# A change to a kernel

A Trainium2 kernel in Tile. Each change is traced through the code before it is run; then its result is given, and at the end why.

## The inputs

From the reference program:

~~~python
D_MODEL = 1024
BATCH = 1
SEQ = 256
DEPTH = 2
D_MIX = D_MODEL
SB_WIDTH = D_MIX // 2
CONV_WIDTH = D_MIX - SB_WIDTH
SB_HEAD_DIM = 64
SB_HEADS = SB_WIDTH // SB_HEAD_DIM
CONV_K = 3
Q_BLOCK = 128
D_FF = 7 * D_MODEL // 2
N_EXPERTS = 8
TOP_K = 2
D_PLE = 256
N_DENSE = (DEPTH + 1) // 2
N_MOE = DEPTH // 2
D_IN_PROJ = 3 * SB_WIDTH + 3 * CONV_WIDTH
EPS = 1e-6
kernel_name = "hybrid_stickbreak_shortconv_moe_ple"
_drawn_inputs = setup_inputs
def setup_inputs(seed: int = 0) -> dict:
    key = jax.random.key(seed)
    ks = jax.random.split(key, 24)
    def nrm(k, shape, scale):
        return jax.random.normal(k, shape, jnp.float32) * scale
    def gain(k, shape):
        return 1.0 + 0.02 * jax.random.normal(k, shape, jnp.float32)
    return {
        "x": nrm(ks[0], (BATCH, SEQ, D_MODEL), 1.0),
        "p": nrm(ks[1], (DEPTH, BATCH, SEQ, D_PLE), 1.0),
        "mix_norm_g": gain(ks[2], (DEPTH, D_MODEL)),
        "w_in": nrm(ks[3], (DEPTH, D_MODEL, D_IN_PROJ), D_MODEL ** -0.5),
        "q_norm_g": gain(ks[4], (DEPTH, SB_HEAD_DIM)),
        "k_norm_g": gain(ks[5], (DEPTH, SB_HEAD_DIM)),
        "conv_w": nrm(ks[6], (DEPTH, CONV_K, CONV_WIDTH), CONV_K ** -0.5),
        "conv_b": nrm(ks[7], (DEPTH, CONV_WIDTH), 0.02),
        "attn_out_g": gain(ks[8], (DEPTH, SB_WIDTH)),
        "conv_out_g": gain(ks[9], (DEPTH, CONV_WIDTH)),
        "w_o": nrm(ks[10], (DEPTH, D_MIX, D_MODEL), D_MIX ** -0.5),
        "ffn_norm_g": gain(ks[11], (DEPTH, D_MODEL)),
        "dense_w1": nrm(ks[12], (N_DENSE, D_MODEL, D_FF), D_MODEL ** -0.5),
        "dense_w3": nrm(ks[13], (N_DENSE, D_MODEL, D_FF), D_MODEL ** -0.5),
        "dense_w2": nrm(ks[14], (N_DENSE, D_FF, D_MODEL), D_FF ** -0.5),
        "router_w": nrm(ks[15], (N_MOE, D_MODEL, N_EXPERTS), D_MODEL ** -0.5),
        "moe_w1": nrm(ks[16], (N_MOE, N_EXPERTS, D_MODEL, D_FF), D_MODEL ** -0.5),
        "moe_w3": nrm(ks[17], (N_MOE, N_EXPERTS, D_MODEL, D_FF), D_MODEL ** -0.5),
        "moe_w2": nrm(ks[18], (N_MOE, N_EXPERTS, D_FF, D_MODEL), D_FF ** -0.5),
        "ple_norm_g": gain(ks[19], (DEPTH, D_MODEL)),
        "ple_gate_w": nrm(ks[20], (DEPTH, D_MODEL, D_MODEL), D_MODEL ** -0.5),
        "ple_proj_w": nrm(ks[21], (DEPTH, D_PLE, D_MODEL), D_PLE ** -0.5),
    }
def setup_inputs(seed=0):
    import zlib
    import numpy as np
    out = dict(_drawn_inputs(seed))
    spreads = {}
    factors = {'q_norm_g': 3.925,
     'k_norm_g': 7.594,
     'attn_out_g': 2.98,
     'conv_out_g': 2.71,
     'ple_norm_g': 29.512,
     'ffn_norm_g': 3.111}
    for name, (base, spread) in spreads.items():
        noise = np.random.default_rng([zlib.crc32(name.encode()), seed]).standard_normal(out[name].shape)
        drawn = base * np.exp(spread * noise) if base else spread * noise
        out[name] = __import__('jax').numpy.asarray(drawn.astype(out[name].dtype))
    for name, factor in factors.items():
        out[name] = (out[name] * factor).astype(out[name].dtype)
    return out
~~~

## The kernel

This version passes the check below. Parts that the changes do not touch are left out, as marked.

~~~python
from contextlib import ExitStack
import concourse.bass as bass
import concourse.tile as tile
from concourse import mybir
from concourse._compat import with_exitstack
F32 = mybir.dt.float32
BF16 = mybir.dt.bfloat16
F32R = mybir.dt.float32r
I32 = mybir.dt.int32
AF = mybir.ActivationFunctionType
ALU = mybir.AluOpType
AX = mybir.AxisListType
PSUM = bass.MemoryType.PSUM
P = 128
D = 1024
S = 256
# ... lines 17 to 22 stand in the diff
PART = 1024
NPART = 5
LOADS = (9, 14)
EMB = 2
EPS = 1e-6
G_MIX, G_FFN, G_PLE = 0, 16, 32
G_ATT, G_CONV = 48, 56
C_W, C_B = 64, 88
G_Q, G_K = 96, 98
ROUTER = 100
NPAR = 164
C_ID, C_LT, C_IOTA, C_E = 0, 128, 256, 384
NCONST = 448
@with_exitstack
def trunk(ctx: ExitStack, tc: tile.TileContext, a, out):
# ... lines 38 to 41 left out
    rawp = pool("rawp", 14)
    wp = pool("wp", NPART)
    xp = pool("xp", 1)
    small = pool("small", 2)
    junkp = pool("junkp", 1)
    acc = pool("acc", 4, space=PSUM)
    mm = pool("mm", 2, space=PSUM)
    tp = pool("tp", 2, space=PSUM)
    tc.keep_in_program_order(nc.scalar.preload_act_table_set("natural_log_exp_and_others"))
    par = const.tile([P, NPAR], F32, name="par")
    nc.sync.dma_start(par, a["par"])
    cst = const.tile([P, NCONST], F32, name="cst")
    ident = cst[:, C_ID:C_ID + P]
    lt = cst[:, C_LT:C_LT + P]
    iota = cst[:, C_IOTA:C_IOTA + P]
    elow = cst[:, C_E:C_E + 64].rearrange("p (e f) -> p e f", f=NE)
    mhalf = const.tile([P, 8], F32, name="mhalf")
# ... lines 59 to 64 stand in the diff
    nc.vector.scalar_tensor_tensor(gqk, par[:, G_Q:G_Q + 2], 0.125, par[:, G_K:G_K + 2],
                                   op0=ALU.mult, op1=ALU.mult)
    h = [state.tile([P, D], F32, name=f"h{t}") for t in range(NT)]
    def load(src, w=2048, n=1):
        raw = rawp.tile([P, w], F32, tag="raw", name="raw")
        for i in range(n):
            cs = slice(i * w // n, (i + 1) * w // n)
            nc.sync.dma_start(raw[:, cs], src[:, cs])
        return raw
    def split(raw, w=PART, pieces=1, eng=nc.vector):
        wh = wp.tile([P, w], F32R, tag="wh", name="wh")
        wl = wp.tile([P, w], F32R, tag="wl", name="wl")
        n = w // pieces
        for i in range(pieces):
            cs = slice(i * n, (i + 1) * n)
            nc.scalar.copy(wh[:, cs], raw[:, cs])
            eng.tensor_sub(wl[:, cs], raw[:, cs], wh[:, cs].bitcast(F32))
        return wh, wl
# ... lines 83 to 85 left out
    for l in range(2):
        plan += [(a["w_in"][l, j, hf], 512 if j < 3 else S) for j in range(6) for hf in range(2)]
        plan += [(a["w_o"][l, n, i], 512) for i in range(2) for n in range(2)]
        for e in range(1 if l == 0 else NE):
            up = [a[n] if l == 0 else a[n][e] for n in (("d_w1", "d_w3") if l == 0 else ("m_w1", "m_w3"))]
            dn = a["d_w2"] if l == 0 else a["m_w2"][e]
            plan += [[(w[b, hf], 512) for w in up for hf in range(2)] + [(dn[b, hf], D) for hf in range(2)]
                     + (emb(l) if (l, e, b) in ((0, 0, NB - 2), (1, NE - 1, EMB - 1)) else [])
                     for b in range(NB)]
        plan += [(a["w_g"][l, n, hf], 512) for n in range(2) for hf in range(2)]
# ... lines 96 to 113 left out
    def loads(upto):
        for i in range(len(ready), min(upto, len(parts))):
            (src, n), c = parts[i]
            if i not in raws:
                w = src.shape[-1]
                raw = load(src, w, 2 if i < 4 else 1)
                for j in range(-(-w // PART)):
                    raws[i + j] = raw[:, j * PART:min(w, (j + 1) * PART)]
    def prepare(upto, eng=nc.vector):
        loads(upto)
        while len(ready) < min(upto, len(parts)):
            i = len(ready)
            n = parts[i][0][1]
            raw = raws.pop(i)
            ready.append([x.rearrange("p (k n) -> p k n", n=n) for x in split(raw, raw.shape[-1], pieces[0], eng)])
    def weights(src=None, n=None, once=False, keep=0):
        if src is not None:
            width = src.shape[-1]
            raw = load(src, width)
# ... lines 133 to 144 left out
        def at(k):
            c = k // kp
            if once and c not in seen:
                seen.add(c)
# ... lines 149 to 152 left out
    def mm3(ps, lh, ll, rh, rl, start, stop):
        nc.tensor.matmul(ps, ll, rh, start=start, stop=False)
        nc.tensor.matmul(ps, lh, rl, start=False, stop=False)
        nc.tensor.matmul(ps, lh, rh, start=False, stop=stop)
    def rstd(dst, ss, n):
        ms = small.tile(list(ss.shape), F32, tag="ms", name="ms")
        nc.vector.tensor_scalar(ms, ss, 1.0 / n, EPS, op0=ALU.mult, op1=ALU.add)
        nc.gpsimd.tensor_tensor(dst, ms, mhalf[:, 0:ss.shape[-1]], op=ALU.pow)
    class TokenRstd:
        def __init__(self, src=None):
            self.src = src or h
            self.ss = small.tile([P, 2, NT], F32, tag="ss", name="ss")
            self.r = None
        def part(self, n):
            for t in range(NT):
                junk = junkp.tile([P, 512], BF16, tag="junk", name="junk")
                nc.scalar.activation(junk, self.src[t][:, n * 512:(n + 1) * 512], AF.Square,
                                     accum_out=self.ss[:, n, t:t + 1])
        def done(self):
            nc.vector.tensor_add(self.ss[:, 0, :], self.ss[:, 0, :], self.ss[:, 1, :])
            self.r = small.tile([P, NT], F32, tag="r", name="r")
            rstd(self.r, self.ss[:, 0, :], D)
    def scaled_split(dh, dl, src, g):
# ... lines 176 to 183 stand in the diff
            self.h, self.l = x_tiles(raw)
            self.rs = TokenRstd(self.src)
        def step(self, k):
            pts = []
            for kk, (pl, tag) in enumerate(((tp, "t"), self.other)):
                pts.append(pl.tile([P, 512], F32, tag=tag, name="pt"))
                for t in range(NT):
                    nc.tensor.transpose(pts[kk][:, t * P:(t + 1) * P],
                                        self.src[t][:, (k + kk) * P:(k + kk + 1) * P], ident)
            for kk in range(2):
                scaled_split(self.h[:, k + kk, :], self.l[:, k + kk, :], pts[kk][:, 0:S],
                             par[:, self.g0 + k + kk:self.g0 + k + kk + 1])
        def rest(self):
            self.step(4)
            self.step(6)
# ... lines 199 to 201 left out
            self.rs.part(0)
            self.rs.part(1)
            self.rs.done()
    def run(chunks, between=()):
        between = dict(between)
        for i, c in enumerate(chunks):
            c()
            for f in between.get(i, ()):
                f()
    def gemm_tokens(xh, xl, k0s, pss, done, srcs=None, first=False, final=False):
        chunks = []
        held = {}
        def chunk(i, t, ks=range(4)):
            if t == 0 and 0 in ks:
                held[i] = weights(*((srcs[i], 512) if srcs is not None else ()))
            if i == 0 and t == 0 and 0 in ks:
                held["ps"] = pss()
            ts = slice(t * P, (t + 1) * P)
            for k in ks:
                kk = k0s[i] + k
                mm3(held["ps"][t], xh[:, kk, ts], xl[:, kk, ts], *held[i](k),
                    start=(i == 0 and k == 0), stop=(i == len(k0s) - 1 and k == 3))
            if i == len(k0s) - 1 and 3 in ks:
                done(t, held["ps"][t])
        def halves(i, t):
            if i == 0:
                held["c"] = [held["ps"][t], *pss(1)]
            for c in range(2):
                cs = slice(c * S, (c + 1) * S)
                ps = held["c"][c][:, 0:S]
                for k in range(4):
                    kk = k0s[i] + k
# ... lines 234 to 251 left out
    def mixer(l, xt, after):
        with tc.tile_pool(name="att", bufs=2) as ap, tc.tile_pool(name="att1", bufs=1) as a1:
            if l == 0:
                xh, xl = x_tiles()
                rs = TokenRstd()
                xsq = rawp.tile([P, KD, S], F32, tag="raw", name="xsq")
                raw = rawp.tile([P, 4, 512], F32, tag="raw", name="raw")
                xr = rawp.tile([P, KD, S], F32, tag="raw", name="xr")
                ready.extend([wp.tile([P, 2, 512], F32R, tag=n, name=n) for n in ("wh", "wl")] for _ in range(2))
# ... lines 261 to 265 left out
                for k in range(KD):
                    scaled_split(xh[:, k, :], xl[:, k, :], xr[:, k, :], par[:, G_MIX + k:G_MIX + k + 1])
                    if k < 4:
                        wh, wl = [x[:, k % 2, :] for x in ready[k // 2]]
# ... lines 270 to 275 left out
            else:
                xh, xl, rs = xt.h, xt.l, xt.rs
            qk = rawp.tile([P, 2, 4, S], F32, tag="raw", name="qk")
# ... lines 279 to 282 left out
                    t = rawp.tile([P, 2, 1024], F32, tag="raw", name="vg")
# ... lines 284 to 286 left out
            qn = rawp.tile([P, 2 * NT, 512], F32, tag="raw", name="qn")
            def tokens_in():
# ... lines 289 to 291 left out
                rs.r = small.tile([P, NT], F32, tag="r", name="r")
# ... lines 293 to 295 left out
                gt = rawp.tile([P, P], F32, tag="raw", name="gt")
# ... lines 297 to 302 left out
            def qkv_done(j):
                def done(t, ps):
                    rt = rs.r[:, t:t + 1]
                    if j == 2:
                        nc.scalar.activation(v_g()[0][:, t, :], ps, AF.Identity, scale=rt)
                        return
                    n = qn[:, j * NT + t, :]
                    nc.scalar.activation(n, ps, AF.Square, scale=rt)
                    s8 = small.tile([P, NH], F32, tag="s8", name="s8")
                    nc.vector.reduce_sum(s8, n.rearrange("p (a d) -> p a d", d=DH), axis=AX.X)
                    r8 = small.tile([P, NH], F32, tag="r8", name="r8")
                    rstd(r8, s8, DH)
                    nc.vector.tensor_scalar(r8, r8, rt, None, op0=ALU.mult)
                    nc.vector.tensor_mul(n.rearrange("p (a d) -> p a d", d=DH),
                                         ps.rearrange("p (a d) -> p a d", d=DH),
                                         r8.rearrange("p (a o) -> p a o", o=1).broadcast_to([P, NH, DH]))
                return done
            def head_T(j, t):
                def go():
                    pt = tp.tile([P, 512], F32, tag="t", name="pt")
# ... lines 323 to 356 left out
                z = acc.tile([P, 512], F32, tag="acc", name="z")
# ... lines 358 to 376 left out
                later = acc.tile([P, 512], F32, tag="acc", name="later")
# ... lines 378 to 401 left out
            def conv_chunk(j, c):
                if c % 2 == 0:
                    held["w"] = weights()
                ps = mm.tile([P, 512], F32, tag="mm", name="pu")
                ms = slice(c % 2 * P, (c % 2 + 1) * P)
                for k in range(KD):
                    wh, wl = held["w"](k)
# ... lines 409 to 467 left out
            def out_done(i, n):
                def done(t, ps):
                    def add():
                        hn = h[t][:, n * 512:(n + 1) * 512]
                        nc.vector.scalar_tensor_tensor(hn, ps, rm[i][:, t:t + 1], hn, op0=ALU.mult, op1=ALU.add)
                    if rm[i] is None:
                        wait.append(add)
                    else:
                        add()
                return done
            part = lambda i, n: gemm_tokens(mh, ml, (i * 4,), banks("po"), out_done(i, n))
# ... lines 479 to 490 left out
    def hidden_T(m, fp):
        pt = tp.tile([P, 512], F32, tag="t", name="pt")
        for c in range(4):
            nc.tensor.transpose(pt[:, c * P:(c + 1) * P], m[:, c * P:(c + 1) * P], ident)
        th = fp.tile([P, 4, P], F32R, tag="th", name="th")
        tl = fp.tile([P, 4, P], F32R, tag="tl", name="tl")
        pv = pt.rearrange("p (c q) -> p c q", q=P)
        nc.scalar.copy(th, pv)
        nc.vector.tensor_sub(tl, pv, th.bitcast(F32))
        return th, tl
    def dense(l, xt, fill, nxt):
        with tc.tile_pool(name="ffn", bufs=4) as fp:
            xh, xl = xt.h, xt.l
            accs = [[None] * 2 for _ in range(NT)]
            def down_part(b, hf, hts, w, n, t):
                if accs[t][n] is None:
                    accs[t][n] = acc.tile([P, 512], F32, tag="acc", name="y")
                th, tl = hts[t]
# ... lines 509 to 519 left out
            for b in range(NB):
# ... lines 521 to 525 left out
                def up_done(t, ps):
                    ms[t] = fp.tile([P, 512], F32, tag="m", name="m", bufs=2)
                    nc.vector.scalar_tensor_tensor(ms[t], ps, xt.rs.r[:, t:t + 1], ss[t],
                                                   op0=ALU.mult, op1=ALU.mult)
                c1 = gemm_tokens(xh, xl, (0, 4), banks("p1", mm, "mm"), gate_done)
                c3 = gemm_tokens(xh, xl, (0, 4), banks("p3", mm, "mm"), up_done)
# ... lines 532 to 534 left out
                elif b == 1:
                    between[0] = [lambda ms=first: prev.extend(hidden_T(ms[t], fp) for t in range(NT))]
                run(c1 + c3, between)
# ... lines 538 to 541 left out
                hts = [hidden_T(ms[0], fp)]
                down(b - 1, 1, prev)
                if b == NB - 1:
                    fill[0]()
                hts.append(hidden_T(ms[1], fp))
# ... lines 547 to 551 left out
            for n in range(2):
                for t in range(NT):
                    for hf in range(2):
                        down_part(NB - 1, hf, prev, w[hf], n, t)
                    if n == 1:
                        if x is None:
                            x = nxt()
                        x.step(t * 2)
                for t in range(NT):
                    hn = h[t][:, n * 512:(n + 1) * 512]
# ... lines 562 to 568 stand in the diff
                self.x[n] = rawp.tile([P, 2, NT, 512], F32R, tag="raw", name="hx")
        def part(self, n, t):
# ... lines 571 to 588 stand in the diff
                                 par[:, G_FFN + l * 8:G_FFN + l * 8 + 8]
                                 .rearrange("p (k o) -> p k o", o=1).broadcast_to([P, KD, NE]))
            self.bits = const.tile([P, 2, P], BF16, tag="bits", name="bits")
            nc.vector.tensor_copy(self.bits[:, 0, :], lt)
            nc.vector.tensor_copy(self.bits[:, 1, :], onesr.bitcast(F32))
        def half(self, n, t):
            pt = tp.tile([P, 4, P], F32, tag="t", name="pt")
            for k in range(4):
                nc.tensor.transpose(pt[:, k, :], h[t][:, (n * 4 + k) * P:(n * 4 + k + 1) * P], ident)
            ts = slice(t * P, (t + 1) * P)
            if t == 0:
                nc.scalar.copy(self.hT[:, n * 4:n * 4 + 4, ts], pt)
            else:
                nc.vector.tensor_copy(self.hT[:, n * 4:n * 4 + 4, ts], pt)
        def step(self, k):
            self.half(0, k // 2)
        def logits(self, n, t):
            for k in range(n * 4, n * 4 + 4):
                nc.tensor.matmul(self.lg[t][:, 0:NE], self.hT[:, k, t * P:(t + 1) * P], self.rg[:, k, :],
                                 start=(k == 0), stop=(k == KD - 1))
        def choose(self, mp, rp):
            self.mp, self.rp = mp, rp
            sh4 = [P, NT, NE, NE]
            lg = rp.tile([P, NT, NE], F32, tag="lg", name="lg")
            nc.scalar.copy(lg[:, 0, :], self.lg[0][:, 0:NE])
            nc.vector.tensor_copy(lg[:, 1, :], self.lg[1][:, 0:NE])
            own = lg.rearrange("p t (e o) -> p t e o", o=1).broadcast_to(sh4)
            oth = lg.rearrange("p t (o f) -> p t o f", o=1).broadcast_to(sh4)
            big = rp.tile(sh4, F32, tag="big", name="big")
            eq = rp.tile(sh4, F32, tag="eq", name="eq")
# ... lines 619 to 624 left out
            rank = rp.tile([P, NT, NE], F32, tag="rank", name="rank")
            nc.vector.reduce_sum(rank, big, axis=AX.X)
            sel = mp.tile([P, NT, NE], F32, tag="sel", name="sel")
            selb = rp.tile([P, NT, NE], BF16, tag="selb", name="selb")
            nc.vector.tensor_single_scalar(selb, rank, 1.5, op=ALU.is_lt)
            nc.vector.tensor_single_scalar(sel, rank, 1.5, op=ALU.is_lt)
            pp = tp.tile([P, 512], F32, tag="t", name="ppos")
            ltb, oneb = self.bits[:, 0, :], self.bits[:, 1, :]
            nc.tensor.matmul(pp[:, 0:8], ltb, selb[:, 0, :], start=True, stop=True)
            nc.tensor.matmul(pp[:, 8:16], ltb, selb[:, 1, :], start=True, stop=False)
            nc.tensor.matmul(pp[:, 8:16], oneb, selb[:, 0, :], start=False, stop=True)
            nc.tensor.matmul(pp[:, 16:24], oneb, selb[:, 0, :], start=True, stop=False)
            nc.tensor.matmul(pp[:, 16:24], oneb, selb[:, 1, :], start=False, stop=True)
            pos = mp.tile([P, NT, NE], F32, tag="pos", name="pos")
            nc.vector.tensor_copy(pos.rearrange("p t e -> p (t e)"), pp[:, 0:16])
            self.sel, self.pos, self.lgs, self.cnts = sel, pos, lg, pp
        def counts(self):
            cmax = self.rp.tile([P, 1], F32, tag="cmax", name="cmax")
# ... lines 643 to 653 stand in the diff
            gate = mp.tile([P, NT, NE], F32, tag="gate", name="gate")
            nc.vector.tensor_sub(gate, lg, bc(top))
            nc.scalar.activation(gate, gate, AF.Exp)
            nc.vector.tensor_mul(gate, gate, self.sel)
            den = rp.tile([P, NT], F32, tag="den", name="den")
            nc.vector.reduce_sum(den, gate, axis=AX.X)
            nc.vector.reciprocal(den, den)
            nc.vector.tensor_mul(gate, gate, bc(den))
            self.gate = gate
# ... lines 663 to 676 stand in the diff
                    pt = pl.tile([P, 512], F32, tag=tag, name="pg")
                pts.append(pt[:, 0:w] if apart else pt[:, kk * S:kk * S + w])
                i = 0
                for t in range(NT):
                    for src in self.parts.block(k + kk, t):
                        nc.tensor.matmul(pts[kk], src,
                                         self.sl[:, t, :, :].rearrange("p i s -> p (i s)"),
                                         start=(i == 0), stop=(i == 2 * NT - 1))
# ... lines 685 to 731 stand in the diff
                    mm3(ys[n], th[:, hf * 2 + c, :], tl[:, hf * 2 + c, :],
                        *[x[:, n * 512:(n + 1) * 512] for x in w(c)],
                        start=(b == 0 and hf == 0 and c == 0), stop=(b == NB - 1 and hf == 1 and c == 1))
        return [lambda: chunk(0), lambda: chunk(1)]
# ... lines 736 to 742 stand in the diff
    def combine(hin, hout, y, slT, gcol, n, pl=tp, tag="t", late=None):
        ns = slice(n * 512, (n + 1) * 512)
        for t in range(NT):
            pc = pl.tile([P, 512], F32, tag=tag, name="pc")
            nc.tensor.matmul(pc, slT[:, t * P:(t + 1) * P], y[1][:, ns], start=True, stop=False)
            nc.tensor.matmul(pc, slT[:, t * P:(t + 1) * P], y[0][:, ns], start=False, stop=True)
            add = (lambda t=t, pc=pc: nc.vector.scalar_tensor_tensor(
                hout[t][:, ns], pc, gcol(t), hin[t][:, ns], op0=ALU.mult, op1=ALU.add))
            if late is None:
                add()
            else:
                late.append(add)
# ... lines 755 to 760 stand in the diff
        def route(self):
            mp, rt = self.mp, self.rt
            n = len(ready)
            rt.logits(0, 0)
            rt.logits(0, 1)
            rt.rs.part(0)
            prepare(n + 1)
            rt.half(1, 0)
# ... lines 769 to 782 stand in the diff
            rt.gates()
            return g
        def main(self, first, fill):
            mp, rt = self.mp, self.rt
            col = lambda e: slice(e, e + 1)
            g = {0: first}
            sT = {}
            ys = {e: [] for e in range(NE)}
            yp = {e: [] for e in range(NE)}
            ht = None
            split = None
            def back(e, n, **where):
# ... lines 795 to 823 stand in the diff
                    if more:
                        if b == 4:
                            g[e // 2 + 1] = self.pair(e // 2 + 1, split)
                        elif b > 4:
                            g[e // 2 + 1].step((b - 5) * 4)
# ... lines 829 to 835 stand in the diff
                            for f in fill:
                                f()
# ... lines 838 to 843 stand in the diff
                for c in range(2):
                    mm3(ys[e][n], ht[0][:, hf * 2 + c, :], ht[1][:, hf * 2 + c, :],
                        *[x[:, n * 512:(n + 1) * 512] for x in w(c)], start=False, stop=(hf == 1 and c == 1))
            w = weights()
            down(w, 0, 0)
            down(w, 0, 1)
            w = weights()
            prepare(used[0] + 1)
            for n in range(2):
                down(w, 1, n)
                y_split(ys[e], yp[e], n)
            prepare(used[0] + 2, nc.gpsimd)
            late = []
            back(e, 0)
            back(e, 1, pl=acc, tag="acc", late=late)
# ... lines 859 to 887 stand in the diff
                st["pp"] = rawp.tile([P, NT, D], F32, tag="raw", name="pp")
# ... lines 889 to 895 stand in the diff
            nc.scalar.copy(st["pp"][:, t, ns], ps)
        return [lambda t=t, n=n: go(t, n) for t in range(NT) for n in range(2)], lambda: st["pp"]
    def gated_embedding(l, pp, xt, p2, nxt=None, src=None):
        def done(n):
            def f(t, ps, part=range(2)):
                for c in part:
                    cs = slice(n * 512 + c * S, n * 512 + (c + 1) * S)
                    sg = p2.tile([P, S], F32, tag="sm"[c], name="sg")
                    src_ = ps[c] if isinstance(ps, list) else ps[:, c * S:(c + 1) * S]
                    nc.scalar.activation(sg, src_, AF.Sigmoid, scale=xt.rs.r[:, t:t + 1])
                    nc.vector.tensor_mul(sg, sg, pp()[:, t, cs])
                    if l == 0:
                        nc.vector.tensor_add(h[t][:, cs], h[t][:, cs], sg)
                    else:
                        nc.vector.tensor_add(sg, sg, xt.src[t][:, cs])
                        nc.sync.dma_start(out[t][:, cs], sg)
            return f
        c = []
        for n in range(2):
            c += gemm_tokens(xt.h, xt.l, (0, 4), banks("pgate"), done(n),
# ... lines 916 to 918 left out
        if nxt is not None:
            def make():
                res["x"] = nxt()
                res["x"].step(0)
            between[6] = [make, lambda: res["x"].step(2)]
        run(c, between)
        return res.get("x")
    with tc.manual_schedule(engines={mybir.EngineType.PE}):
        ffn = mixer(0, None, lambda: Transposed(G_FFN, (acc, "acc")))
        prep, pp = embedding()
        xt = dense(0, ffn, prep, lambda: Transposed(G_PLE, raw=True))
# ... lines 930 to 939 stand in the diff
                xt = Transposed(G_PLE + 8, src=moe.out)
                xt.step(0)
                xt.step(2)
                for f in late:
                    f()
                gated_embedding(1, pp, xt, mp, None, src)
            with tc.manual_schedule(engines={mybir.EngineType.Activation, mybir.EngineType.DVE}):
                loads(len(ready) + 2 * LOADS[0])
                late = moe.main(moe.route(), prep)
# ... lines 949 to 955 stand in the diff
                last(pp, a["w_g"][1])
def _layout(inp):
    import numpy as np
    f = {k: np.asarray(v) for k, v in inp.items()}
    c = np.ascontiguousarray
    def rows(w, kb, nb):
        lead = w.shape[:-2]
# ... lines 963 to 967 left out
    def down(w):
        lead = w.shape[:-2]
        w = w.reshape(*lead, NB, 2, 2, P, D)
        i = len(lead)
        return c(w.transpose(*range(i), i, i + 1, i + 3, i + 2, i + 4).reshape(*lead, NB, 2, P, 2 * D))
# ... lines 973 to 975 left out
    par = np.empty((P, NPAR), np.float32)
    col = lambda g, n: g.reshape(2, n, P).transpose(2, 0, 1).reshape(P, 2 * n)
    par[:, G_MIX:G_MIX + 16] = col(f["mix_norm_g"], 8)
    par[:, G_FFN:G_FFN + 16] = col(f["ffn_norm_g"], 8)
    par[:, G_PLE:G_PLE + 16] = col(f["ple_norm_g"], 8)
    par[:, G_ATT:G_ATT + 8] = col(f["attn_out_g"], 4)
    par[:, G_CONV:G_CONV + 8] = col(f["conv_out_g"], 4)
    par[:, C_W:C_W + 24] = f["conv_w"].reshape(2, 3, 4, P).transpose(3, 0, 1, 2).reshape(P, 24)
    par[:, C_B:C_B + 8] = col(f["conv_b"], 4)
    par[:, G_Q:G_Q + 2] = np.concatenate([f["q_norm_g"], f["q_norm_g"]], 1).T
    par[:, G_K:G_K + 2] = np.concatenate([f["k_norm_g"], f["k_norm_g"]], 1).T
    par[:, ROUTER:ROUTER + 64] = f["router_w"][0].reshape(8, P, NE).transpose(1, 0, 2).reshape(P, 64)
# ... lines 988 to 1025 left out
~~~

## The check

Each version is built for the chip and then run in the instruction-level simulator with its race detector on. The run must end, and the outputs must be finite and agree with the reference within bounds. A version can fail by a data race, a semaphore race, a deadlock, NaN or inf, wrong values, a read of memory that it has not written, or a refusal by the build. The simulator fills memory that was never written with NaN and refuses most reads of bytes that still belong to an earlier tile. Tile gives a tile its slot at its first write; tiles of one tag take their slots in the order in which the code first writes them, while other ready work may be reordered; a deadlock over slots is found when the kernel is built.

## Change 1, to the kernel above

~~~diff
--- before.py
+++ after.py
@@ -17,6 +17,7 @@
 NT = S // P
 KD = D // P
 NE = 8
+CAP = 96
 NH = 8
 DH = 64
 NB = 7
@@ -59,6 +60,7 @@
     nc.vector.memset(mhalf, -0.5)
     gtr = const.tile([P, P], F32R, name="gtr")
     onesr = const.tile([P, P], F32R, name="onesr")
+    late_const = {}
     one1 = const.tile([P, 1], F32, name="one1")
     nc.vector.memset(one1, 1.0)
     gqk = const.tile([P, 2], F32, name="gqk")
@@ -176,8 +178,10 @@
         nc.scalar.activation(dh, src, AF.Identity, scale=g)
         nc.vector.scalar_tensor_tensor(dl, src, g, dh.bitcast(F32), op0=ALU.mult, op1=ALU.subtract)
     def x_tiles(raw=False):
-        return [rawp.tile([P, KD, S], F32R, tag="raw", name=n) if raw else xp.tile([P, KD, S], F32R, tag=n, name=n)
-                for n in ("xh", "xl")]
+        if raw:
+            return [rawp.tile([P, KD, S], F32R, tag="raw", name=n) for n in ("xh", "xl")]
+        x = xp.tile([P, 2, KD, S], F32R, tag="x", name="x")
+        return [x[:, 0], x[:, 1]]
     class Transposed:
         def __init__(self, g0, other=(mm, "mm"), raw=False, src=None):
             self.g0, self.other, self.src = g0, other, src or h
@@ -562,7 +566,8 @@
                     nc.vector.tensor_add(hn, hn, accs[t][n])
             return x
     class Parts:
-        def __init__(self):
+        def __init__(self, r):
+            self.r = r
             self.x = {}
         def half(self, n):
             if n not in self.x:
@@ -571,18 +576,17 @@
             self.half(n)
             hh, hl = self.x[n][:, 0, t, :], self.x[n][:, 1, t, :]
             hn = h[t][:, n * 512:(n + 1) * 512]
-            nc.scalar.copy(hh, hn)
-            nc.vector.tensor_sub(hl, hn, hh.bitcast(F32))
+            scaled_split(hh, hl, hn, self.r()[:, t:t + 1])
         def block(self, k, t):
             return [self.x[k // 4][:, i, t, k % 4 * P:(k % 4 + 1) * P] for i in (1, 0)]
     class Route:
         def __init__(self, l):
             self.l = l
             self.rs = TokenRstd()
-            self.split = Parts()
+            self.split = Parts(lambda: self.r)
             self.split.half(0)
             self.split.half(1)
-            self.hT = xp.tile([P, KD, S], F32, tag="xh", name="hT")
+            self.hT = xp.tile([P, KD, S], F32, tag="x", name="hT")
             self.lg = [mm.tile([P, 512], F32, tag="mm", name="plg") for _ in range(NT)]
             self.rg = const.tile([P, KD, NE], F32, tag="rg", name="rg")
             nc.vector.tensor_mul(self.rg, par[:, ROUTER:ROUTER + 64].rearrange("p (k e) -> p k e", e=NE),
@@ -643,11 +647,13 @@
             nc.vector.reduce_max(cmax, self.cnts[:, 16:24], axis=AX.X)
             self.cnt = self.mp.tile([P, 1], I32, tag="cnt", name="cnt")
             nc.vector.tensor_copy(self.cnt, cmax)
+        def factors(self, mp):
+            self.rs.done()
+            self.r = mp.tile([P, NT], F32, tag="rk", name="rk")
+            nc.vector.tensor_copy(self.r, self.rs.r)
         def gates(self):
-            mp, rp, r, lg = self.mp, self.rp, self.rs.r, self.lgs
+            mp, rp, r, lg = self.mp, self.rp, self.r, self.lgs
             bc = lambda c: c.rearrange("p (t o) -> p t o", o=1).broadcast_to([P, NT, NE])
-            self.r = mp.tile([P, NT], F32, tag="rk", name="rk")
-            nc.vector.tensor_copy(self.r, r)
             nc.vector.tensor_mul(lg, lg, bc(r))
             top = rp.tile([P, NT], F32, tag="top", name="top")
             nc.vector.reduce_max(top, lg, axis=AX.X)
@@ -663,14 +669,20 @@
     class Gather:
         def __init__(self, rt, pos, es, mp, parts, raw):
             self.rt, self.n, self.mp, self.parts = rt, len(es), mp, parts
-            self.sl = mp.tile([P, NT, self.n, P], F32R, tag="sl", name="sl")
+            self.sl = mp.tile([P, NT, self.n, CAP], F32R, tag="sl", name="sl")
             for t in range(NT):
                 for i, e in enumerate(es):
-                    nc.vector.tensor_scalar(self.sl[:, t, i, :], iota, pos[:, t, e], rt.sel[:, t, e],
+                    nc.vector.tensor_scalar(self.sl[:, t, i, :], iota[:, 0:CAP], pos[:, t, e], rt.sel[:, t, e],
                                             op0=ALU.is_equal, op1=ALU.mult)
-            self.h, self.l = x_tiles(raw)
+            if raw:
+                self.halves = [rawp.tile([P, 4, self.n, 2, CAP], F32R, tag="raw", name="xg") for _ in range(2)]
+            else:
+                x = xp.tile([P, 2, 4, self.n, 2, CAP], F32R, tag="x", name="xg")
+                self.halves = [x[:, 0], x[:, 1]]
+        def x(self, k, i):
+            return self.halves[k // 4][:, k % 4, i]
         def step(self, k, pl=tp, tag="t", apart=False):
-            w = self.n * P
+            w = self.n * CAP
             pts = []
             for kk in range(2):
                 if apart or not pts:
@@ -685,47 +697,62 @@
                         i += 1
             for kk in range(2):
                 gc = G_FFN + self.rt.l * 8 + k + kk
-                scaled_split(self.h[:, k + kk, 0:w], self.l[:, k + kk, 0:w], pts[kk],
-                             par[:, gc:gc + 1])
+                x = self.halves[k // 4][:, (k + kk) % 4]
+                scaled_split(x[:, :, 0, :], x[:, :, 1, :],
+                             pts[kk].rearrange("p (i s) -> p i s", s=CAP), par[:, gc:gc + 1])
         def slots(self, i):
             pt = tp.tile([P, 512], F32, tag="t", name="psl")
-            sl = [self.sl[:, t, i, :].bitcast(F32) for t in range(NT)]
             for t in range(NT):
-                nc.tensor.transpose(pt[:, t * P:(t + 1) * P], sl[t], ident)
-            for t in range(NT):
-                nc.tensor.matmul(pt[:, S:S + 1], sl[t], self.rt.r[:, t:t + 1], start=(t == 0), stop=(t == NT - 1))
-            slT = self.mp.tile([P, S], F32R, tag="slT", name="slT")
-            rk = self.mp.tile([P, 1], F32, tag="rslot", name="rslot")
-            nc.scalar.copy(rk, pt[:, S:S + 1])
-            nc.scalar.copy(slT, pt[:, 0:S])
-            return slT, rk
-    def expert_up(ws, b, g, i, rk, fp):
-        ts = slice(i * P, (i + 1) * P)
+                nc.tensor.transpose(pt[0:CAP, t * P:(t + 1) * P], self.sl[:, t, i, :].bitcast(F32), ident)
+            slT = self.mp.tile([CAP, S], F32R, tag="slT", name="slT")
+            nc.scalar.copy(slT, pt[0:CAP, 0:S])
+            return slT
+    def expert_up(ws, b, x, fp):
         st = {}
         def chunk(j, hf):
             if hf == 0:
-                st[j] = mm.tile([P, 512], F32, tag="mm", name="pe")
+                st[j] = [acc.tile([P, 512], F32, tag="acc", name="pe") for _ in range(2)]
             w = weights(ws[j](b, hf), 512) if ws else weights(once=True)
             for k in range(4):
                 kk = hf * 4 + k
-                mm3(st[j], g.h[:, kk, ts], g.l[:, kk, ts], *w(k),
-                    start=(kk == 0), stop=(kk == KD - 1))
+                wh, wl = w(k)
+                xk = x(kk)
+                for q in range(4):
+                    ps = st[j][q // 2]
+                    o = q % 2 * CAP
+                    qs = slice(q * P, (q + 1) * P)
+                    nc.tensor.matmul(ps[:, o:o + CAP], wl[:, qs], xk[:, 0, :], start=(kk == 0 and q % 2 == 0),
+                                     stop=False, skip_group_check=True)
+                    nc.tensor.matmul(ps[:, 0:4 * CAP].rearrange("p (a s) -> p a s", a=2)[:, :, o:o + CAP],
+                                     wh[:, qs], xk, start=False, stop=False, skip_group_check=True)
             if hf == 1:
-                if j == 0:
-                    st["s"] = fp.tile([P, 512], F32, tag="s", name="s")
-                    nc.scalar.activation(st["s"], st[0], AF.Silu, scale=rk())
-                else:
-                    st["m"] = fp.tile([P, 512], F32, tag="m", name="m")
-                    nc.vector.scalar_tensor_tensor(st["m"], st[1], rk(), st["s"], op0=ALU.mult, op1=ALU.mult)
-        return [lambda j=j, hf=hf: chunk(j, hf) for j in range(2) for hf in range(2)], st
+                st["lo", j] = fp.tile([P, 2, 2 * CAP], F32R, tag="lo", name="lo")
+                for i in range(2):
+                    nc.scalar.copy(st["lo", j][:, i, :], st[j][i][:, 2 * CAP:4 * CAP])
+        def fold(j):
+            for i in range(2):
+                nc.tensor.matmul(st[j][i][:, 0:2 * CAP], late_const["identr"], st["lo", j][:, i, :], start=False, stop=True,
+                                 skip_group_check=True)
+            if j == 0:
+                st["s"] = fp.tile([P, 2, 2 * CAP], F32, tag="s", name="s")
+                for i in range(2):
+                    nc.scalar.activation(st["s"][:, i, :], st[0][i][:, 0:2 * CAP], AF.Silu)
+                return
+            m = fp.tile([P, 4, CAP], F32, tag="m", name="m")
+            mf = m.rearrange("p q s -> p (q s)")
+            for i in range(2):
+                nc.vector.tensor_mul(mf[:, i * 2 * CAP:(i + 1) * 2 * CAP], st[1][i][:, 0:2 * CAP], st["s"][:, i, :])
+            th = fp.tile([P, 4, CAP], F32R, tag="th", name="th")
+            tl = fp.tile([P, 4, CAP], F32R, tag="tl", name="tl")
+            nc.scalar.copy(th, m)
+            nc.vector.tensor_sub(tl, m, th.bitcast(F32))
+            st["t"] = (th, tl)
+        return [lambda j=j, hf=hf: chunk(j, hf) for j in range(2) for hf in range(2)], fold, st
     def expert_down(w2, b, ht, ys):
-        st = []
         def chunk(hf):
-            if hf == 0:
-                st.extend(ht())
             if b == 0 and hf == 0:
-                ys.extend(acc.tile([P, 512], F32, tag="acc", name="y") for _ in range(2))
-            th, tl = st
+                ys.extend(mm.tile([P, 512], F32, tag="mm", name="y")[0:CAP, :] for _ in range(2))
+            th, tl = ht
             w = weights(w2(b, hf), D) if w2 else weights(once=True)
             for c in range(2):
                 for n in range(2):
@@ -736,7 +763,7 @@
     def y_split(ys, y, n):
         if not y:
             t = rawp.tile([P, 2, D], F32R, tag="raw", name="y")
-            y.extend((t[:, 0], t[:, 1]))
+            y.extend((t[0:CAP, 0], t[0:CAP, 1]))
         ns = slice(n * 512, (n + 1) * 512)
         nc.scalar.copy(y[0][:, ns], ys[n])
         nc.vector.tensor_sub(y[1][:, ns], ys[n], y[0][:, ns].bitcast(F32))
@@ -755,6 +782,8 @@
     class Moe:
         def __init__(self, rt, m1, mp):
             self.rt, self.m1, self.mp, self.out = rt, m1, mp, None
+            late_const["identr"] = m1.tile([P, P], F32R, tag="identr", name="identr")
+            nc.gpsimd.tensor_copy(late_const["identr"], ident)
         def pair(self, p, parts):
             return Gather(self.rt, self.rt.pos, [slice(e, e + 1) for e in (2 * p, 2 * p + 1)], self.mp,
                           parts, p % 2 == 1)
@@ -769,14 +798,16 @@
             rt.half(1, 1)
             rt.logits(1, 0)
             rt.logits(1, 1)
+            rt.rs.part(1)
+            rt.factors(self.m1)
+            loads(n + 2 * LOADS[1])
+            rt.split.part(0, 0)
+            rt.split.part(0, 1)
+            rt.choose(self.m1, self.m1)
+            g = self.pair(0, rt.split)
             rt.split.part(1, 0)
             rt.split.part(1, 1)
-            loads(n + 2 * LOADS[1])
-            rt.choose(self.m1, self.m1)
-            g = self.pair(0, rt.split)
             rt.counts()
-            rt.rs.part(1)
-            rt.rs.done()
             prepare(n + 2)
             for i, k in enumerate(range(0, KD, 2)):
                 g.step(k, *((acc, "acc") if i % 2 else (tp, "t")), apart=True)
@@ -795,29 +826,29 @@
                 if self.out is None:
                     t = rawp.tile([P, NT, D], F32, tag="raw", name="hout")
                     self.out = [t[:, 0], t[:, 1]]
-                combine(self.out if e else h, self.out, yp[e], sT[e][0], lambda t: rt.gate[:, t, col(e)], n, **where)
+                combine(self.out if e else h, self.out, yp[e], sT[e], lambda t: rt.gate[:, t, col(e)], n, **where)
             for e in range(NE):
+                xg = lambda k, e=e: g[e // 2].x(k, e % 2)
                 for b in range(NB):
-                    up, st = expert_up(None, b, g[e // 2], e % 2, lambda: sT[e][1], mp)
+                    up, fold, st = expert_up(None, b, xg, mp)
                     pe_, pb = (e, b - 1) if b else (e - 1, NB - 1)
-                    dn = expert_down(None, pb, lambda: ht, ys[pe_]) if pe_ >= 0 else ()
+                    dn = expert_down(None, pb, ht, ys[pe_]) if pe_ >= 0 else ()
                     up[0]()
                     more = e % 2 == 1 and e < NE - 1
                     if more and b == 4:
-                        split = Parts()
+                        split = Parts(lambda: rt.r)
                         split.part(0, 0)
                         split.part(0, 1)
                     if more and b == 5:
                         split.part(1, 0)
                         split.part(1, 1)
-                    if (e, b) == (0, 1):
-                        ht = hidden_T(ht, mp)
                     if b == 0:
                         sT[e] = g[e // 2].slots(e % 2)
                     up[1]()
                     if b == 1 and e:
                         back(e - 1, 0)
                     up[2]()
+                    fold(0)
                     if b == 1 and e:
                         back(e - 1, 1)
                     up[3]()
@@ -829,7 +860,7 @@
                             g[e // 2 + 1].step((b - 5) * 4 + 2)
                     if dn:
                         dn[0]()
-                    ht = hidden_T(st["m"], mp) if dn else st["m"]
+                    fold(1)
                     if dn:
                         dn[1]()
                         if (e, b) == (NE - 1, EMB):
@@ -838,6 +869,7 @@
                         if pb == NB - 1:
                             y_split(ys[pe_], yp[pe_], 0)
                             y_split(ys[pe_], yp[pe_], 1)
+                    ht = st["t"]
             e = NE - 1
             ahead[0] = 1
             def down(w, hf, n):
@@ -859,29 +891,32 @@
             return late
         def over(self):
             rt, mp = self.rt, self.mp
-            pos2 = self.m1.tile([P, NT, NE], F32, tag="pos2", name="pos2")
-            nc.vector.tensor_single_scalar(pos2, rt.pos, float(-P), op=ALU.add)
-            split = Parts()
+            split = Parts(lambda: rt.r)
             for n in range(2):
                 for t in range(NT):
                     split.part(n, t)
-            with tc.For_i(0, NE, 1) as e:
-                ce = bass.ds(e, 1)
-                g = Gather(rt, pos2, [ce], mp, split, False)
-                for k in range(0, KD, 2):
-                    g.step(k)
-                slT, rk = g.slots(0)
-                ys, y = [], []
-                w = lambda name: (lambda b, hf: a[name][ce, b, hf].rearrange("o p n -> (o p) n"))
-                for b in range(NB):
-                    up, st = expert_up([w("m_w1"), w("m_w3")], b, g, 0, lambda: rk, mp)
-                    run(up)
-                    ht = hidden_T(st["m"], mp)
-                    run(expert_down(w("m_w2"), b, lambda: ht, ys))
-                for n in range(2):
-                    y_split(ys, y, n)
-                    combine(self.out, self.out, y, slT, lambda t: rt.gate[:, t, ce], n)
-    def embedding(srcs=None):
+            for past in range(CAP, S, CAP):
+                pos2 = self.m1.tile([P, NT, NE], F32, tag="pos2", name="pos2")
+                nc.vector.tensor_single_scalar(pos2, rt.pos, float(-past), op=ALU.add)
+                with tc.For_i(0, NE, 1) as e:
+                    ce = bass.ds(e, 1)
+                    g = Gather(rt, pos2, [ce], mp, split, False)
+                    for k in range(0, KD, 2):
+                        g.step(k)
+                    slT = g.slots(0)
+                    ys, y = [], []
+                    w = lambda name: (lambda b, hf: a[name][ce, b, hf].rearrange("o p n -> (o p) n"))
+                    for b in range(NB):
+                        up, fold, st = expert_up([w("m_w1"), w("m_w3")], b, lambda k: g.x(k, 0), mp)
+                        run(up[0:2])
+                        fold(0)
+                        run(up[2:4])
+                        fold(1)
+                        run(expert_down(w("m_w2"), b, st["t"], ys))
+                    for n in range(2):
+                        y_split(ys, y, n)
+                        combine(self.out, self.out, y, slT, lambda t: rt.gate[:, t, ce], n)
+    def embedding(srcs=None, where=(mm, "mm")):
         st = {}
         def go(t, n):
             if not st:
@@ -889,7 +924,7 @@
                 st["p"], st["w"] = [weights(*x) for x in srcs] if srcs else (weights(), weights(keep=1))
             ts = slice(t * P, (t + 1) * P)
             ns = slice(n * 512, (n + 1) * 512)
-            ps = mm.tile([P, 512], F32, tag="mm", name="ppp")
+            ps = where[0].tile([P, 512], F32, tag=where[1], name="ppp")
             for k in range(2):
                 mm3(ps, *[x[:, ts] for x in st["p"](k)], *[x[:, ns] for x in st["w"](k)],
                     start=(k == 0), stop=(k == 1))
@@ -930,10 +965,8 @@
         with tc.tile_pool(name="ple2", bufs=2) as p2:
             mix = gated_embedding(0, pp, xt, p2, lambda: Transposed(G_MIX + 8))
         rt = mixer(1, mix, lambda: Route(1))
-        rt.split.part(0, 0)
-        rt.split.part(0, 1)
         with tc.tile_pool(name="moe1", bufs=1) as m1, tc.tile_pool(name="moe2", bufs=2) as mp:
-            prep, pp = embedding()
+            prep, pp = embedding(where=(tp, "t"))
             moe = Moe(rt, m1, mp)
             pieces[0] = 1
             def last(pp, src=None, late=()):
@@ -949,7 +982,7 @@
                 ahead[0] = 3
                 last(pp, late=late)
             n = nc.values_load(rt.cnt[0:1, 0:1], min_val=0, max_val=S)
-            with tc.If(n > P):
+            with tc.If(n > CAP):
                 moe.over()
                 prep, pp = embedding(emb(1))
                 run(prep)
~~~

### Trace

1. The hunks in order.
- `CAP = 96` is added.
- A `late_const` dict is added.
- `x_tiles`: one `xp` tile of tag "x", [P,2,KD,S].
- `Parts` takes `r`; `part` scales by `self.r()`; `hT` moves to tag "x".
- `factors` now writes `self.r`.
- `Gather`: `sl` is CAP wide; `halves` come from "raw" or "x"; `slT` is [CAP,S].
- `expert_up`: two "acc" tiles per j, weights stationary, new tile "lo", new `fold`.
- `expert_down`: `ys` moves to "mm", rows 0:96; `y_split` uses rows 0:96.
- `Moe` writes `identr` on GpSimd.
- `route` is reordered.
- `main`: `fold` calls and `ht = st["t"]`.
- `over`: passes at 96 and 192.
- `embedding` takes `where`; the second one uses "t"; the test becomes `n > CAP`.

2. Bank layout in `chunk`. Here `o` is 0 or 96. The `wl` matmul writes `ps[:, o:o+96]`. The `wh` matmul views columns 0:384 as [2,192] and writes o:o+96 and 192+o:288+o, from `xk` of shape [P,2,96]. So hi·wh lands with hi·wl, and lo·wh lands 192 columns higher. All 384 fp32 columns lie inside one 512-column bank, and the three products of `mm3` are all present.

3. Do the written-bits survive? The Trainium skill, page "PSUM — Partial Sum Buffer", states that a start matmul clears the bits of the whole bank, and that a later matmul without start overwrites where the bit is clear. It allows groups to share a bank if only the first matmul starts and the columns are disjoint.
- kk=0, q=0: `start=(kk == 0 and q % 2 == 0)` is true. The bank is cleared and 0:96 is written. The `wh` matmul adds on 0:96 and overwrites 192:288.
- kk=0, q=1: no start. 96:192 is overwritten, then added to, and 288:384 is overwritten.
- q=2 and q=3 do the same in `st[j][1]`, another bank.
- kk=1 to 7 add everywhere.

Each tile gets exactly one start, so the sums hold.

4. `fold`. `lo[:, i, :]` is copied from columns 192:384 after hf=1. The identity matmul adds it to 0:192 with `start=False`, on bits still set, since no other start reaches a live tile's bank. It reads "lo", which read the bank, so the copy precedes the write. Column order is q%2 then slot, so `mf[:, i*192:(i+1)*192]` gives `m[:, 2i + q%2, :]`, hidden block q. `th[:, hf*2+c, :]` is then [128,96] as lhsT and gives 96 output rows, matching `ys[n]`. Silu needs no `rk`, since the rstd now enters in `Parts.part`.

5. Who writes the new names first?
- `identr` is written in `Moe.__init__`, SBUF to SBUF on GpSimd with no PSUM operand, before any `fold`. Whether the builder takes a float32r output there, the Trainium skill does not say.
- `self.r`: `rt.rs.part(0)`, `rt.rs.part(1)` and `rt.factors` all precede `rt.split.part(0, 0)`.
- `g.step` reads both halves of the split, and `part(1, 0)` and `part(1, 1)` precede it.
- `ht`: at (0,0) `pe_` is -1 and `dn` is empty. `ht = st["t"]` is set at the end of that trip and bound by `expert_down` at (0,1). The tail takes the (7,6) pair.

6. Tag "acc", 4 slots. j=0 takes two tiles and j=1 takes two, which makes four. The j=0 pair is released by `fold(0)` and its Silu, the j=1 pair by `fold(1)` and `tensor_mul`. Both come before the next trip's `up[0]` and `up[2]` in PE order. In `route` the `apart` gather tiles are drained by `scaled_split`. The tail's two `late` tiles come after the last fold, so a fifth live tile never arises.

7. Tag "mm", 2 slots. `ys[e]` holds both from the down of (e,0), which runs in trip (e,1). `ys[e-1]` was drained by `y_split` in trip (e,0), where `pb == NB - 1`. `plg` is drained in `choose`. Can `fill` at (7, EMB) need a third slot while `ys[7]` is live? `embedding(where=(tp, "t"))` closes that. In the `If` branch, `embedding(emb(1))` uses "mm" after `over` has drained its `ys`. The steps of `Transposed` in `last` use "mm" after the tail's `y_split`.

8. Tags of `mp`, 2 slots.
- "th"/"tl": trip b-1's pair is read by `dn[1]` after `fold(1)` writes trip b's, which makes two. Trip b+1's write follows that `dn[1]`.
- "lo" takes two per trip, each consumed by its fold.
- "sl": pair p+1 is written in trip (2p+1, 4), after `slots(1)` of pair p at b=0.
- "slT": `sT[e]` is written at (e,0) while `sT[e-1]` waits for `back` at b=1, so two are live, and `sT[e-2]` is finished.

9. Tag "x", 1 slot, now shared by `hT`, the xh/xl pair, the even gathers and the gathers of `over`. `hT` is last read by `rt.logits(1, 1)`, and pair 0 first writes in `g.step`, later. Pair 2 is first written in trip (3,4) or later, while pair 0 was last read at (1,6). `Route` writes `hT` while `mix` may still hold the slot. `mix` is read by the input projections, and the `w_o` steps use `mh, ml`. The lines that place `after()` are left out. In bytes: 2·8·256·4 = 16384 for the pair, 2·4·2·2·96·4 = 12288 for a gather, 8192 for `hT`. The maximum equals the old two tags of 8192 each. A raw half is 6144 bytes, under the 8192 slot. "lo" adds 3072 and `identr` 512, while "s", "m", "th", "tl" and "sl" each shrink by 512 per slot.

10. `Gather.step`. With n=2, w=192, and `pt[:, kk*256 : kk*256+192]` stays in the bank. The kk=1 group starts after the kk=0 group has ended, and data outlives the cleared bits. `halves[k // 4][:, (k + kk) % 4]` for k=0,2,4,6 covers blocks 0 to 7, the same index as `x(k, i)`. In `slots` the transpose of [128,96] fills `pt[0:96]`, and only those rows are copied. `combine` contracts over 96 partitions on both operands.

11. Overflow. 512 choices over 8 experts average 64, so a count above 96 is possible. `range(96, 256, 96)` gives 96 and 192. With `iota[:, 0:CAP]` the three passes cover positions 0-95, 96-191 and 192-287, each token once. `pos2` has one slot and its second write waits on the first loop. `self.out` was finished by `back(e, 0)`, and `late` runs in `last` before `values_load`. In `over` with n=1, `xk` is still [P,2,96].

12. Weighing. No printed line gives a certain fault. The riskiest new access is the unstarted accumulation into columns 96:384 of each "acc" tile. It is closed by `start=(kk == 0 and q % 2 == 0)`, one clear per bank ahead of disjoint columns. The remaining risks, in the order they would be met: a build refusal of the split two-block matmul output or of the float32r copy on GpSimd, then a slot cycle on "x" or "raw" in unprinted lines, then rounding in the float32r "lo" copy, which touches only a small correction term. The forecast is a pass.

Verdict before the run: it passes the check (chance of passing: 66 in 100).

### Result

The version deadlocked.

~~~text
DeadlockException: Deadlock detected!
Tile hx_4696 (needed by I-4847, InstActivation from kernel.py::178) is waiting for a slot of tag 'raw' of pool 'rawp' (bufs=14); all of that tag's slots are held by raw_4772, raw_4774, raw_4776, raw_4778, raw_4780, raw_4782, raw_4784, raw_4786, raw_4788, raw_4837, raw_4839, raw_4841, raw_4843, raw_4845.
If the tiles on a line above must be live at the same time, raise bufs= for their tag or give some of them another tag.
  line 1055, in kernel: with tile.TileContext(nc) as tc:
~~~

## Trying a fix

The message says that hx_4696, first written by the activation I-4847 in `scaled_split`, finds all 14 slots of tag "raw" held by tiles named raw. Their numbers form two runs: nine, 4772 to 4788, from `loads(len(ready) + 2 * LOADS[0])`, then five, 4837 to 4845, from `loads(n + 2 * LOADS[1])`. The change removed the two early `rt.split.part` calls and put every `part` of `route` behind the second load. ACT and DVE keep program order there, and the splits that would free a raw tile stand later, so nothing moves. The repair chosen here is to give both hx tiles slots before the last five loads. Restoring the early calls would read `self.r` before `factors` sets it, so the load moves behind `rt.split.part(1, 1)`.

~~~diff
--- before.py
+++ after.py
@@ -801,5 +801,4 @@
             rt.rs.part(1)
             rt.factors(self.m1)
-            loads(n + 2 * LOADS[1])
             rt.split.part(0, 0)
             rt.split.part(0, 1)
@@ -808,4 +807,5 @@
             rt.split.part(1, 0)
             rt.split.part(1, 1)
+            loads(n + 2 * LOADS[1])
             rt.counts()
             prepare(n + 2)
~~~

Nine loads and two hx tiles make eleven; three more loads fill the 14 slots. The last two wait for the gather to finish with hx, and nothing in the printed lines of `route` asks for "raw" after them. Later, the second odd-pair xg tile is first written at b=6 rather than b=5, behind more loads; hx, xg and hout still total five beside them. A numeric or slot fault in the unsimulated rest remains possible; a pass is likelier. Chance of passing: 68 in 100.

The patched version passed the check.

The run confirms that the deadlock is gone and that the check finds nothing else; the patched version was not run on a chip. The patch cures the fault: both hx tiles hold slots before the last five loads. It gives up issuing those loads ahead of `rt.choose` and the four `rt.split.part` calls. Moving `loads` just below `rt.split.part(0, 1)`, which was not tried, would not be enough by the same count: the first nine loads and half 0 of hx take ten slots, four of the five loads fill the 14, and the first write of half 1 in `rt.split.part(1, 0)` would again wait ahead of the splits that would free a raw tile.

## Why change 1 failed

The deciding rule is the check's own: a tile takes its slot at its first write, in code order within a tag, so `self.split.half(0)` in `Route` reserves nothing. Before the change, half 0 was written after `mixer`, ahead of the first loads, and half 1 just before the second `loads`. Surplus loads could then wait without blocking the later release.

On a chip. The build stops while the instructions are being ordered, so no program exists and nothing reaches a chip.

The trace in hindsight. No step counted the slots of "raw". Step 1 wrote only "`route` is reordered" and omitted the removal of the two `rt.split.part(0, …)` lines after `mixer`. Step 5 checked `rt.split.part(0, 0)` for data order alone. Steps 6 to 9 counted "acc", "mm", the `mp` tags and "x"; for "raw" step 9 gave only a size, "under the 8192 slot". No step mentions the moved `loads` at all.

`LOADS = (9, 14)` against `pool("rawp", 14)` was the printed warning. Step 12 placed a slot cycle on "raw" "in unprinted lines", which was false: the deciding lines stand in the diff and in the printed kernel. Its sentence "No printed line gives a certain fault" was false for the same reason.

The byte sums of step 9 recount correctly. The split matmul output, the GpSimd copy, tag "x" and "lo", named as risks, all remain in the patched version, which passes.

To carry over. When a prefetch call or a tile's first write is moved within a shared tag, list the first writes in code order and count the held slots against `bufs`. If the prefetch can fill the tag, check that no later first write has to run before the releasing instruction, by a dependence or by an engine order that the code holds.
